# Two-layer trunk with attention, convolution, gating and product-key experts

A Trainium2 kernel in Tile, and a series of changes to it. Each change is traced through the code, then its result is given.

For each of two layers the kernel runs `mixing`, then `retrieval`, which picks 128 experts per token, then `experts`, which treats 160 tokens densely and 96 by gathered rows. Weights arrive as chunks in the order of `Src.seq`: `dma_ahead` loads them into `raw` slots, into the `hi`/`lo` slots for "aside", or into fixed arena regions for "early", and `cast_step` consumes them in that order. The modulation columns in `mods`, six groups of eight per layer, are sums of `w_ada` rows times `cact`, made by `ada_chunk` or by the steps of `pool_ada` and completed by `ada_end`. Large buffers are views of one `arena` of 128 slots of 256 fp32 columns, so many of them share bytes at different times. Tracked dependencies order the accesses to the same bytes as the code lists them.

## The inputs

The reference program's inputs, by name, type and shape:

~~~text
x: float32 [1, 256, 1024]
c: float32 [1, 1024]
rel_bias: float32 [32, 8]
w_ada: float32 [2, 1024, 6144]
b_ada: float32 [2, 6144]
norm1_g: float32 [2, 1024]
norm2_g: float32 [2, 1024]
w_in: float32 [2, 1024, 2048]
q_norm_g: float32 [2, 64]
k_norm_g: float32 [2, 64]
attn_sink: float32 [2, 8]
conv_w: float32 [2, 3, 256]
sgu_w: float32 [2, 4, 128, 128]
sgu_b: float32 [2, 4, 128]
out_norm_g: float32 [2, 1024]
w_out: float32 [2, 1024, 1024]
peer_wq: float32 [2, 1024, 2048]
peer_sub_keys: float32 [2, 8, 2, 128, 128]
peer_down: float32 [2, 16384, 1024]
peer_up: float32 [2, 16384, 1024]
~~~

## The kernel

This version passes the check below. Parts that the changes do not touch are left out, as marked.

~~~python
from collections import deque
from contextlib import ExitStack
import concourse.bass as bass
import concourse.tile as tile
from concourse import mybir
from concourse._compat import with_exitstack
from concourse.masks import make_identity
F32 = mybir.dt.float32
F32R = mybir.dt.float32r
F16 = mybir.dt.float16
U32 = mybir.dt.uint32
AF = mybir.ActivationFunctionType
OP = mybir.AluOpType
AX = mybir.AxisListType
P = 128
DEPTH = 2
S = 256
DC = 8
D = 1024
EPS = 1e-6
GATE_SCALE = 2.0 ** 14
NEG_FILL = -3.4028234663852886e38
V_ADA, V_N1, V_N2, V_OG, V_SINK, V_CONV, V_QG, V_KG, NVEC = 0, 48, 56, 64, 72, 80, 86, 87, 88
SH1, SC1, G1, SH2, SC2, G2 = (8 * i for i in range(6))
NP = 64
RAW = 7
AHEAD = 300
GROUPS = ("q0", "q1", "kv", "sv", "cc", "ch", "cb", "su")
IN_ORDER = ('q0', 'q1', 'kv', 'sv', 'cc', 'ch', 'cb', 'su')
WHOLE_IN = ((0, 1, 2, 3, 4, 5, 6, 7, 8, 9, 10, 11, 12, 13, 14, 15), (0, 1))
WHOLE_PQ = (0, 1)
WHOLE_OUT = ((4, 5), ())
OUT_ORDER = ((4, 5, 1, 0, 2, 6, 7, 3), (4, 5, 0, 3, 2, 1, 6, 7))
PLAN0 = ((5, 'qk_sums'), (7, 'k_norm lg01'), (8, 'exp sm01'), (9, 'v_tok lg00 sm00'), (10, 'lg10 lg11'), (11, 'pt01 pt00 cz'), (12, 'sm11 inv0 sm10 sg'), (13, 'pt10 pt11 pv0 inv1 ao0'), (14, 'cy as0 gs4 pv1 an0'), (15, 'gn4 mix'), (16, 'ao1 as1 sqrt'), (18, 'an1'), (19, 'gs6'), (20, 'gn6'))
PLAN1 = ((5, 'qk_sums k_norm'), (6, 'v_tok'), (7, 'lg10 exp'), (8, 'lg01 lg00 sm00'), (10, 'lg11'), (11, 'sm01 cz'), (12, 'sg'), (13, 'pt00 pt01 sm10 pv0'), (14, 'inv0 ao0 cy pt10'), (15, 'sm11 pt11 inv1 gs4 pv1 as0 ao1 gn4 mix'), (16, 'as1 an0'), (17, 'an1 sqrt'), (20, 'gs6 gn6'))
G_LAST = 124
OUT_AT = (3, 5, 6, 7)
DENSE = (160, 160)
QUEUE_LAG = 4
PICKS_LAG = 2
WHERE_LAG = 4
SETS_LAG = (0, 6, 11)
SETS_KNOWN = 17
D_FIRST = 8
DOT_SLOW = 0.3
DOT_RATE = (0.9, 0.92)
RETIRE = 9
AHEAD_AT = (8, 12, 16, 36, 40, 44, 48, 52, 56, 60, 64, 68, 100, 28, 32)
KEPT = 100
POOL_AT = ((0, 4), (104, 108))
FLUSH = 6
AHEAD_FIRST = 4
ASIDES_AT = ((20,) * 6 + (60, 72), ())
ASIDES_UP = (4, 60)
F_FIRST = 4
F_LAST = 124
HELD = 2
FILL = 1.5
FILL_DOWN = (2.2, 2.1)
EARLY = (112, 116, 96, 100, 64, 68)
SUMS_AT = 5
def token_sets(n):
    out, off = [], 0
    for m in (64, 32, 16, 8):
        if n & m:
            out.append((off, m))
            off += m
    assert off == n and len(out) <= 3
    return out
@with_exitstack
def hybrid_trunk(ctx: ExitStack, tc: tile.TileContext, x_in, c_in, vec_in, w_ada, w_in, w_out, w_pq,
                 keys, down, down_rows, up, rel_bias, sgu_w, sgu_b, out):
    nc = tc.nc
    consts = ctx.enter_context(tc.tile_pool(name="consts", bufs=1))
    stream = ctx.enter_context(tc.tile_pool(name="stream", bufs=1))
    work = ctx.enter_context(tc.tile_pool(name="work", bufs=1))
    psum = ctx.enter_context(tc.tile_pool(name="psum", bufs=1, space=bass.MemoryType.PSUM))
    dram = ctx.enter_context(tc.tile_pool(name="dram", bufs=1, space=bass.MemoryType.DRAM))
    ident = consts.tile([P, P], F32, name="ident")
    make_identity(nc, ident)
    ones = consts.tile([P, 1], F32, name="ones")
    nc.vector.memset(ones, 1.0)
    bdiag = consts.tile([P, P], F32, name="bdiag")
# ... lines 84 to 86 left out
    centre = consts.tile([P, P], F32, name="centre")
    nc.vector.scalar_tensor_tensor(centre, bdiag, -1.0 / 64, ident, op0=OP.mult, op1=OP.add)
    eps = consts.tile([P, 1], F32, name="eps")
    nc.vector.memset(eps, EPS)
    spare = consts.tile([P, 1], F32, name="spare")
    iota2 = consts.tile([P, P, 2], F16, name="iota2")
    nc.gpsimd.iota(iota2, pattern=[[1, P], [0, 2]], base=0, channel_multiplier=0,
                   allow_small_or_imprecise_dtypes=True)
    iota16 = consts.tile([P, 16, 16], F16, name="iota16")
    nc.gpsimd.iota(iota16, pattern=[[1, 16], [0, 16]], base=0, channel_multiplier=0,
                   allow_small_or_imprecise_dtypes=True)
    vec = consts.tile([P, DEPTH, NVEC], F32, name="vec")
    nc.scalar.dma_start(vec, vec_in)
    arena = consts.tile([P, 128, S], F32, name="arena")
    flat = arena.rearrange("p a b -> p (a b)")
    picks = consts.tile([P, S // 4, 2, 4], F16, name="picks")
    parts = consts.tile([P, 2, S], F32, name="parts")
    chosen = consts.tile([P, 2, P], F32, name="chosen")
    pairs = consts.tile([P, 2, S - min(DENSE)], F32, name="pairs")
    fold = [consts.tile([P, S - t], F32, name=f"fold{n}") for n, t in enumerate(DENSE)]
# ... lines 107 to 110 left out
    x_dram = dram.tile([P, DC * S], F32, name="x_dram")
    def region(at, *shape):
        n = 1
        for s in shape:
            n *= s
        v = flat[:, at:at + n]
        if len(shape) == 2:
            v = v.rearrange("p (a b) -> p a b", b=shape[1])
        elif len(shape) == 3:
            v = v.rearrange("p (a b c) -> p a b c", b=shape[1], c=shape[2])
        return v
    X = region(56 * S, DC, S)
    R_P = region(0, 16, S)
    R_KN = region(16 * S, 1, S)
    R_SQ = region(17 * S, 5, S)
    R_HF = region(104 * S, DC, S)
    R_U = region(104 * S, DC, S + 1)
    R_M = region(112 * S, DC, S)
    R_RX = region(100 * S, 4, P)
    R_RB = region(96 * S, 2, 512)
    R_VT = region(23 * S, 2, P)
    R_Z = region(24 * S, 2, S + 2)
    R_CV = region(27 * S, 2, S)
    R_Y = region(29 * S, DC, S)
    R_YS = region(37 * S, DC, S)
    R_BIAS = region(45 * S, 8, S)
    R_SW = region(53 * S, 4, P)
    R_SB = region(55 * S, 2, P)
    R_L0 = region(64 * S, 8, P)
    R_L1 = region(68 * S, 8, S)
    R_PT = region(76 * S, 6, 4 * P)
    R_VN = region(88 * S, 2, 256)
    R_MX = region(92 * S, 2, S)
    R_H = region(37 * S, DC, S)
    R_QT = region(64 * S, 16, S)
    R_ON = [region(at * S, D).bitcast(F16).rearrange("p (k c) -> p k c", k=4) for at in (112, 116)]
    assert max(DENSE) * P <= 88 * S
    R_HX = region(88 * S, DC, S)
    SLOTS_OPEN = [region(at * S, D) for at in (96, 104)]
    SLOTS_UP = [region(at * S, D) for at in (88, 92, 112, 116)]
    R_S = region(20 * S, 2, 16, P)
    R_KEYS = region(96 * S, 16, P)
    R_CAND = region(96 * S, 8, 80)
    R_OH = region(104 * S, 4, S).rearrange("p a b -> p (a b)").bitcast(F16).rearrange(
        "p (h i k) -> p h i k", h=8, i=16)
    R_TE = region(64 * S, 16, S).rearrange("p a b -> p (a b)").bitcast(F16).rearrange(
        "p (b h j i k) -> p b h j i k", b=2, h=8, j=2, i=16)
    R_TS = region(112 * S, 2, 8 * 32)
    R_TI = region(114 * S, 2, 8 * 32)
    R_SCR = region(116 * S, 2, 256)
    R_PK = region(118 * S, 10, P)
    jobs = deque()
    ready = deque()
    raws = {}
    cact = region(123 * S, 4, S).rearrange("p a b -> p (a b)")
    nc.sync.dma_start(cact, bass.AP(tensor=c_in.tensor, offset=c_in.offset, ap=[[0, P], [1, D]]))
    nc.sync.dma_start(X, x_in)
    nc.scalar.activation(cact, cact, AF.Silu)
    class Src:
        credit = 0.0
# ... lines 171 to 173 left out
        later = []
        aside = 0
        asides = deque()
        limits = []
        starts = []
        ring = []
    def dma_ahead(upto):
        while Src.loaded < min(upto, len(Src.seq)):
            kind, src, raw = Src.seq[Src.loaded]
            if kind == "aside":
                raw = stream.tile([P, D], F32, name="aside", tag=("hi", "lo")[Src.aside % 2], bufs=3)
                Src.aside += 1
            elif kind != "early":
                raw = stream.tile([P, D], F32, name="raw", tag="raw", bufs=RAW)
            if kind == "second":
                Src.later.append((Src.loaded, raw, src))
            else:
                nc.sync.dma_start(raw, src)
            raws[Src.loaded] = raw
            Src.loaded += 1
    fills = deque(), deque()
    def run_fill(budget):
        Src.credit = min(budget, Src.credit + budget)
        while (fills[0] or fills[1]) and Src.credit > 0:
            cost, fn = (fills[1] or fills[0]).popleft()
            fn()
            Src.credit -= cost
    def pool_ada(layer, groups, buffers, shared=0):
        jobs = [8 * g + p for g in groups for p in range(8)]
        bufs = [region(at * S, D) for at in buffers]
        def load(n):
            if n < len(jobs):
                nc.gpsimd.dma_start(bufs[n % len(bufs)], w_ada[layer, jobs[n]])
        def step(n):
            if n == 0:
                for m in range(len(bufs)):
                    load(m)
            raw, col = bufs[n % len(bufs)], jobs[n]
            if n % 2 < shared:
                nc.vector.scalar_tensor_tensor(raw, raw, 1.0, cact, op0=OP.mult, op1=OP.mult,
                                               accum_out=mods[layer][:, col:col + 1])
            else:
                nc.gpsimd.tensor_tensor(raw, raw, cact, op=OP.mult)
                nc.scalar.activation(raw, raw, AF.Copy, accum_out=mods[layer][:, col:col + 1])
            load(n + len(bufs))
        def finish():
            for g in groups:
                ada_end(layer, 8 * g + 7, 8)
        return [lambda n=n: step(n) for n in range(len(jobs))], finish
    def ada_chunk(layer, col, raw):
        nc.vector.scalar_tensor_tensor(raw, raw, 1.0, cact, op0=OP.mult, op1=OP.mult,
                                            accum_out=mods[layer][:, col:col + 1])
        n = 8
        if layer == 0 and col < G1:
            n = 1
        ada_end(layer, col, n)
    def ada_end(layer, col, n):
        if (col + 1) % n == 0:
            lo = col + 1 - n
            m = mods[layer][:, lo:lo + n]
            nc.vector.tensor_add(m, m, vec[:, layer, V_ADA + lo:V_ADA + lo + n])
            if lo // 8 in (SC1 // 8, SC2 // 8):
                at = lo % 8 + (V_N1 if lo // 8 == SC1 // 8 else V_N2)
                nc.vector.scalar_tensor_tensor(m, m, 1.0, vec[:, layer, at:at + n], op0=OP.add, op1=OP.mult)
    def load_more(k):
        while Src.loaded < min([len(Src.seq)] + Src.limits) and (Src.ring[Src.loaded + 1] == Src.ring[Src.loaded]
                                             or Src.ring[Src.loaded] <= Src.ring[k + 1] + RAW - 2):
            dma_ahead(Src.loaded + 1)
    def cast_step(late=None):
# ... lines 243 to 248 left out
        kind, _, arg = Src.seq[k]
        raw = raws.pop(k)
        Src.cast += 1
        if kind == "aside":
            Src.asides.append((k, lambda: ada_chunk(arg[0], arg[1], raw)))
        elif kind == "ada":
            ada_chunk(arg[0], arg[1], raw)
        elif kind in ("whole", "early", "second"):
            ready.append((raw, None))
        else:
            hi = stream.tile([P, D], F32R, name="hi", tag="hi", bufs=3)
            lo = stream.tile([P, D], F32R, name="lo", tag="lo", bufs=3)
            def low():
                if arg is None:
                    nc.vector.tensor_sub(lo, raw, hi.bitcast(F32))
                else:
                    nc.vector.scalar_tensor_tensor(lo, raw, arg, hi.bitcast(F32), op0=OP.mult,
                                                   op1=OP.subtract)
            with tc.high_priority(offset=AHEAD):
                if arg is None:
                    nc.scalar.copy(hi, raw)
                else:
                    nc.scalar.activation(hi, raw, AF.Copy, scale=arg)
                if late is None:
                    low()
                else:
# ... lines 275 to 278 left out
    def run_aside(least=4):
        if Src.asides and Src.asides[0][0] <= Src.cast - least:
            Src.asides.popleft()[1]()
    def run_late(late):
        while late:
            late.pop(0)()
    def next_chunk(ahead=2, late=None):
        while len(ready) < 1 + ahead and cast_step(late):
            pass
        return ready.popleft()
    mods = [consts.tile([P, 48], F32, name=f"mod{i}") for i in range(DEPTH)]
    def ada(layer, groups, kind="ada"):
        return [(kind, w_ada[layer, p], (layer, p)) for g in groups for p in range(8 * g, 8 * g + 8)]
    def mix(a, b, first=0, last=None):
        last = len(a) if last is None else last
        o, used = list(a[:first]), 0
        for n, t in enumerate(a[first:]):
            o.append(t)
            want = min(len(b), len(b) * (n + 1) // max(1, last - first))
            o += b[used:want]
            used = want
        return o + b[used:]
    def mats(src, layer, n, kind="mat"):
        return [(kind, src[layer, p], None) for p in range(n)]
    seq = []
    for layer in range(DEPTH):
        body = [("whole" if n in WHOLE_IN[layer] else "mat", w_in[layer, n], None) for n in range(16)]
        tail = [("whole" if k in WHOLE_OUT[layer] else "mat", w_out[layer, k], vec[:, layer, V_OG + k:V_OG + k + 1])
                for k in OUT_ORDER[layer]]
        if layer == 0:
            first = []
            for d in range(DC):
                first += [("ada", w_ada[0, o + d], (0, o + d)) for o in (SC1, SH1)]
            head = [("early", b[1], region(at * S, 4, S).rearrange("p a b -> p (a b)"))
                    for b, at in zip(body, EARLY)]
            n = len(head)
            body = head + body[n:]
            body = first[:2] + body[:n] + first[2:] + mix(body[n:], ada(0, [2, 3, 4]))
        body += tail
        seq += body + [("whole" if n in WHOLE_PQ else "mat", w_pq[layer, n], None) for n in range(16)]
        dn, un = ([t if n % 2 else ("second", *t[1:]) for n, t in enumerate(mats(w, layer, 128, "whole"))]
                  for w in (down, up))
        for n, at in enumerate(AHEAD_AT):
            dn[AHEAD_FIRST + n] = ("early", dn[AHEAD_FIRST + n][1], region(at * S, D))
        aside = ada(0, [5], "aside") + ada(1, [2], "aside")
        for n, at in reversed(tuple(enumerate(ASIDES_AT[layer]))):
            dn.insert(at, aside[n])
        if layer + 1 < DEPTH:
            un = mix(un, aside[len(ASIDES_AT[layer]):], *ASIDES_UP)
        Src.starts.append(len(seq))
        seq += dn + un
    Src.seq = seq
    for t in seq:
        Src.ring.append(Src.ring[-1] + was if Src.ring else 0)
        was = t[0] not in ("early", "aside")
    Src.ring.append(Src.ring[-1] + was)
    dma_ahead(RAW)
    def products(dst, w, cols, k, start, stop, **kw):
        hi, lo = w
        if lo is None:
            nc.tensor.matmul(dst, hi[:, cols], k[0], start=start, stop=stop, **kw)
            return
# ... lines 341 to 343 left out
    def part(w, whole, d):
        return (whole[:, d, :],) if w[1] is None else (hh[:, 0, d, :S], hh[:, 1, d, :S])
    def chunk_mm(dst, w, n=S, x=R_HF):
        for d in range(DC):
            products(dst[:, :n], w, slice(d * P, (d + 1) * P), [k[:, :n] for k in part(w, x, d)], d == 0,
                     d == DC - 1)
    def bank(tag, bufs):
        return psum.tile([P, 512], F32, name=tag, tag=tag, bufs=bufs)
    def rstd(dst, ss, n):
        nc.scalar.activation(dst, ss, AF.Sqrt, scale=1.0 / n, bias=eps)
        nc.vector.reciprocal(dst, dst)
    def spread(r):
        ps = bank("g", 2)
        for b in range(2):
            nc.tensor.matmul(ps[:, b * P:(b + 1) * P], r[:, b:b + 1].to_broadcast([P, P]), ident,
                             start=True, stop=True)
        return ps
    def preload(func, after):
        nc.scalar.activation(spare, after, func, scale=0.0, bias=eps)
    def updates(acc, mod, g):
        return [lambda d=d: nc.vector.scalar_tensor_tensor(
            X[:, d, :], acc[d // 2][:, (d % 2) * S:(d % 2 + 1) * S], mod[:, g + d:g + d + 1], X[:, d, :],
            op0=OP.mult, op1=OP.add) for d in range(DC)]
    def sums(ss, d, last):
        for b in range(2):
            nc.tensor.matmul(ss[:, b:b + 1], R_YS[:, d, b * P:(b + 1) * P], ones[:, 0:1],
                             start=(d == 0 and b == 0), stop=last, skip_group_check=True)
    def inv_rms(ss):
        r = work.tile([P, 2], F32, name="rn", tag="rn", bufs=2)
        rstd(r, ss[:, :2], D)
        return spread(r)[:, :S]
    def scaled(dst, mod, sc, sh, rs, d):
        nc.vector.scalar_tensor_tensor(R_H[:, d, :], X[:, d, :], mod[:, sc + d:sc + d + 1], rs,
                                       op0=OP.mult, op1=OP.mult)
        nc.scalar.activation(dst, R_H[:, d, :], AF.Identity, bias=mod[:, sh + d:sh + d + 1])
# ... lines 379 to 389 left out
    def bridge(layer, sc, sh, update, late):
# ... lines 391 to 395 left out
        def square(d):
            if d < 6:
                nc.scalar.activation(R_YS[:, d, :], X[:, d, :], AF.Square)
            else:
                nc.vector.tensor_mul(R_YS[:, d, :], X[:, d, :], X[:, d, :])
        def join(d):
            nc.vector.tensor_add(R_YS[:, d % 2, :], R_YS[:, d % 2, :], R_YS[:, d, :])
        def multiply(d):
            for j in range(2):
                nc.tensor.matmul(ps[j][:, :S + 1], w[j][:, d * P:(d + 1) * P], R_U[:, d, :], start=(d == 0),
                                 stop=(d == DC - 1))
# ... lines 407 to 421 left out
        r = work.tile([P, 2], F32, name="rn", tag="rn", bufs=2)
# ... lines 423 to 427 left out
        shift = work.tile([P, 2], F32, name="shift", tag="shift", bufs=2)
        y = R_M[:, 1:3, :]
        def outputs():
            nc.scalar.copy(R_M[:, 3, :], rs)
            for j in range(2):
                nc.scalar.copy(shift[:, j:j + 1], ps[j][:, S:S + 1])
                nc.vector.tensor_mul(y[:, j, :], ps[j][:, :S], R_M[:, 3, :])
            return y, shift
        def scale(d):
            nc.vector.tensor_mul(R_H[:, d:d + 2, :], R_U[:, d:d + 2, :S], rs[:, None, :].to_broadcast([P, 2, S]))
        def make(d):
            nc.scalar.activation(hh[:, 0, d, :S], R_H[:, d, :], AF.Identity, bias=mod[:, sh + d:sh + d + 1])
        def low(d):
            nc.vector.scalar_tensor_tensor(hh[:, 1, d, :S], R_H[:, d, :], mod[:, sh + d:sh + d + 1],
                                           hh[:, 0, d, :S].bitcast(F32), op0=OP.add, op1=OP.subtract)
# ... lines 443 to 459 left out
        return outputs, second_pair
    def first_chunks(ps, steps):
        n = 2 * len(ps)
        w = [next_chunk(ahead=0) for _ in range(n)]
# ... lines 464 to 477 left out
    def tables_rest(layer):
# ... lines 479 to 481 left out
        qg = work.tile([P, 1], F32, name="qg", tag="qg", bufs=1)
        nc.vector.tensor_scalar(qg, vec[:, layer, V_QG:V_QG + 1], 0.125, None, op0=OP.mult)
        return qg
    def other_form(layer):
        if layer == 0 and len(WHOLE_IN[0]) < 16:
            for d in range(0, DC, 2):
                nc.scalar.copy(hh[:, 0, d:d + 2, :S], R_HF[:, d:d + 2, :])
                nc.vector.tensor_sub(hh[:, 1, d:d + 2, :S], R_HF[:, d:d + 2, :], hh[:, 0, d:d + 2, :S].bitcast(F32))
    def mixing(layer, qg, update=None, late=None):
        mod = mods[layer]
        def first_q(y, shift):
            b = work.tile([P, 2], F32, name="sq", tag="sq", bufs=1)
            nc.vector.tensor_scalar(b, shift, qg, None, op0=OP.mult)
            for j in range(2):
                nc.scalar.activation(R_P[:, j, :], y[:, j, :], AF.Identity, scale=qg, bias=b[:, j:j + 1])
                nc.scalar.activation(R_SQ[:, j, :], y[:, j, :], AF.Square, bias=shift[:, j:j + 1])
        def evac(n, ps):
            pair = GROUPS.index(IN_ORDER[n])
            if pair < 2:
                nc.scalar.activation(R_P[:, 2 * pair:2 * pair + 2, :].rearrange("p a b -> p (a b)"), ps,
                                     AF.Copy, scale=qg)
                nc.scalar.activation(R_SQ[:, 2 * pair:2 * pair + 2, :].rearrange("p a b -> p (a b)"), ps,
                                     AF.Square)
            else:
                nc.scalar.activation(R_P[:, 2 * pair:2 * pair + 2, :].rearrange("p a b -> p (a b)"), ps,
                                     AF.Copy)
                if pair == 2:
                    nc.scalar.activation(R_SQ[:, 4, :], ps[:, :S], AF.Square)
        rq = work.tile([P, 20], F32, name="rq", tag="rq", bufs=1)
# ... lines 511 to 527 left out
        def v_tok():
            ps = bank("g", 2)
            for b in range(2):
                nc.tensor.transpose(ps[:, b * P:(b + 1) * P], R_P[:, 5, b * P:(b + 1) * P], ident)
            nc.scalar.copy(R_VT.rearrange("p a b -> p (a b)"), ps[:, :2 * P])
        ls = (R_L0, R_L1)
        ms = [work.tile([P, 4, 8], F32, name=f"m{b}", tag=f"m{b}", bufs=1) for b in range(2)]
# ... lines 535 to 593 left out
        def attn_sums(b):
# ... lines 595 to 598 left out
            r = work.tile([P, 1], F32, name="ra", tag="ra", bufs=2)
            rstd(r, ps[:, 0:1], 512)
            return r
        def whole_norm(chunks, t, r):
            for c in chunks:
                nc.vector.scalar_tensor_tensor(R_M[:, c, t], R_Y[:, c, t], vec[:, layer, V_OG + c:V_OG + c + 1],
                                               r, op0=OP.mult, op1=OP.mult)
# ... lines 606 to 619 left out
        def sgu_norm():
# ... lines 621 to 626 left out
            st = work.tile([P, 8], F32, name="st", tag="st", bufs=1)
# ... lines 628 to 655 left out
        def conv_y():
            nc.vector.tensor_mul(R_Y[:, 4:6, :], R_CV, R_P[:, 12:14, :])
        def group_sums(a):
# ... lines 659 to 664 left out
            r = work.tile([P, 2], F32, name="rg", tag="rg", bufs=2)
# ... lines 666 to 677 left out
        def chunk(n):
            if n % 2 == 0:
                bufs[n // 2] = bank("ch", 2)
            chunk_mm(bufs[n // 2][:, (n % 2) * S:(n % 2 + 1) * S], next_chunk())
        got = {}
        def keep(name, fn, *args):
            return lambda: got.__setitem__(name, fn(*args))
        tasks = {
            "qk_sums": qk_sums, "v_tok": v_tok, "k_norm": k_norm, "sg": sgu_norm, "mix": sgu_mix,
            "exp": lambda: preload(AF.Exp, R_KN[:, 0, 0:1]),
            "sqrt": lambda: preload(AF.Sqrt, ms[1][:, 3, 7:8]),
# ... lines 689 to 702 left out
        def run_tasks(at):
            for name in plan.get(at, ()):
                tasks[name]()
# ... lines 706 to 712 left out
        else:
            first = 4
            outputs, second_pair = bridge(layer, SC1, SH1, update, late)
            ps = bank("acc", 4)
            second_pair(ps)
            first_q(*outputs())
            manual.close()
            evac(1, ps)
        other_form(layer)
        steps, finish = pool_ada(1, [3, 4], POOL_AT[1], 1) if layer else ([], None)
        for n in range(2, 16):
            for step in steps[len(steps) * (n - 2) // 14:len(steps) * (n - 1) // 14]:
                step()
            if n >= first:
                chunk(n)
                if n % 2 == 1:
                    evac(n // 2, bufs[n // 2])
            run_tasks(n)
        run_tasks(16)
        acc = [bank("acc", 4) for _ in range(4)]
        late = []
        for n, k in enumerate(OUT_ORDER[layer]):
            if n == 4:
                nc.gpsimd.dma_start(R_KEYS, keys[layer])
                if finish is not None:
                    finish()
            if n < 7:
                w = next_chunk()
            else:
                manual.enter_context(tc.manual_schedule())
                w = next_chunk()
                cast_step()
                cast_step(late)
            for d in range(DC):
                products(acc[d // 2][:, (d % 2) * S:(d % 2 + 1) * S], w, slice(d * P, (d + 1) * P),
# ... lines 748 to 752 left out
    def retrieval(layer, update, late):
        known.clear()
        T = DENSE[layer]
        def top16(items):
            for s, v, ix, scr in items:
                nc.vector.max(out=v[:, :8], in_=s)
            for s, v, ix, scr in items:
                nc.vector.max_index(out=ix[:, :8], in_max=v[:, :8], in_values=s)
            for s, v, ix, scr in items:
                nc.vector.match_replace(out=scr, in_to_replace=v[:, :8], in_values=s, imm_value=NEG_FILL)
            for s, v, ix, scr in items:
                nc.vector.max(out=v[:, 8:], in_=scr)
            for s, v, ix, scr in items:
                nc.vector.max_index(out=ix[:, 8:], in_max=v[:, 8:], in_values=scr)
        def top_keys(b, hps):
            top16([(R_S[:, b, hp, :], R_TS[:, b, hp * 16:(hp + 1) * 16],
                    R_TI[:, b, hp * 16:(hp + 1) * 16].bitcast(U32), R_SCR[:, hp % 2, :P]) for hp in hps])
        best = R_PK[:, 0, :]
        pos = R_PK[:, 1, :]
        rank = R_PK[:, 2, :].bitcast(F16).rearrange("p (j n) -> p j n", j=2)
        tmp = R_PK[:, 3:6, :]
        sel = R_PK[:, 6:9, :]
        red = R_PK[:, 9, :]
        def expand(b, h):
            t = R_TI[:, b, h * 32:(h + 1) * 32].bitcast(U32).rearrange("p (j i) -> p j i", j=2)
            nc.gpsimd.tensor_copy(R_TE[:, b, h], t[:, :, :, None].to_broadcast([P, 2, 16, 16]))
        narrowed = region(99 * S, P).bitcast(F16).rearrange("p (h j i) -> p h j i", h=8, j=2)
        def narrow():
            nc.vector.tensor_copy(narrowed.rearrange("p h j i -> p (h j i)"), R_TI[:, 0].bitcast(U32))
        def cand(b):
            ts = R_TS[:, b].rearrange("p (h j k) -> p h j k", h=8, j=2)
            nc.vector.tensor_tensor(R_CAND[:, :, 0:16], ts[:, :, 0, 0:1].to_broadcast([P, 8, 16]),
                                    ts[:, :, 1, :], op=OP.add)
            nc.vector.tensor_tensor(R_CAND[:, :, 16:72].rearrange("p h (i k) -> p h i k", i=7),
                                    ts[:, :, 0, 1:8][:, :, :, None].to_broadcast([P, 8, 7, 8]),
                                    ts[:, :, 1, 0:8][:, :, None, :].to_broadcast([P, 8, 7, 8]), op=OP.add)
            nc.vector.tensor_tensor(R_CAND[:, :, 72:80], ts[:, :, 0, 8:16],
                                    ts[:, :, 1, 0:1].to_broadcast([P, 8, 8]), op=OP.add)
        def top_cand(hs):
            top16([(R_CAND[:, h, :], best[:, h * 16:(h + 1) * 16], pos[:, h * 16:(h + 1) * 16].bitcast(U32),
                    R_SCR[:, h % 2, h // 2 % 2 * P:h // 2 % 2 * P + 80]) for h in hs])
        def ranks():
# ... lines 795 to 798 left out
            p = tmp[:, 1, :]
            nc.vector.tensor_scalar(u, u, 1.0, 0.0, op0=OP.subtract, op1=OP.max)
            nc.vector.scalar_tensor_tensor(u, p, 64.0, u, op0=OP.subtract, op1=OP.max)
            nc.vector.tensor_copy(rank[:, 0], u)
            g = tmp[:, 2, :]
            nc.vector.tensor_scalar(g, p, 15.5, -8.0, op0=OP.is_gt, op1=OP.mult)
            nc.vector.scalar_tensor_tensor(u, u, 1.0, g, op0=OP.add, op1=OP.mult)
            nc.vector.tensor_add(u, u, p)
            nc.vector.tensor_scalar(rank[:, 1], u, 0.0, None, op0=OP.max)
        def match(j):
            r = rank[:, j].rearrange("p (h k) -> p h k", h=8)
            nc.vector.tensor_tensor(R_OH, r[:, :, None, :].to_broadcast([P, 8, 16, 16]),
                                    iota16[:, None, :, :].to_broadcast([P, 8, 16, 16]), op=OP.is_equal)
        def times(b, j):
            index = R_TE[:, 1, :, j] if b else narrowed[:, :, j, :, None].to_broadcast([P, 8, 16, 16])
            nc.vector.tensor_tensor(R_OH, R_OH, index, op=OP.mult)
        def total(j):
            for n in (8, 4, 2):
                nc.vector.tensor_add(R_OH[:, :, :n], R_OH[:, :, :n], R_OH[:, :, n:2 * n])
            nc.vector.tensor_add(sel[:, j, :].rearrange("p (h k) -> p h k", h=8), R_OH[:, :, 0], R_OH[:, :, 1])
        def exponents():
            bv = best.rearrange("p (h k) -> p h k", h=8)
            g = sel[:, 2, :].rearrange("p (h k) -> p h k", h=8)
            nc.vector.tensor_sub(g, bv, bv[:, :, 0:1].to_broadcast([P, 8, 16]))
            nc.scalar.activation(sel[:, 2, :], sel[:, 2, :], AF.Exp)
        def gate():
            g = sel[:, 2, :].rearrange("p (h k) -> p h k", h=8)
            nc.vector.tensor_reduce(red[:, :8], g, op=OP.add, axis=AX.X)
            nc.vector.reciprocal(red[:, :8], red[:, :8])
            nc.vector.tensor_mul(g, g, red[:, :8][:, :, None].to_broadcast([P, 8, 16]))
        def choose():
            nc.vector.scalar_tensor_tensor(chosen[:, 0, :], sel[:, 1, :], float(P), sel[:, 0, :], op0=OP.mult,
                                           op1=OP.add)
            nc.vector.tensor_copy(chosen[:, 1, :], sel[:, 2, :])
# ... lines 833 to 868 left out
        for d in range(DC):
            nc.scalar.activation(R_HX[:, d, :], R_H[:, d, :], AF.Identity, bias=shifts[:, d:d + 1])
        Src.limits = [Src.starts[layer] + AHEAD_FIRST + n for n in (10, 13)]
        steps, finish = pool_ada(1, [0, 1] if layer == 0 else [5], POOL_AT[0])
        for pair in range(1, 8):
            for step in steps[len(steps) * (pair - 1) // 7:len(steps) * pair // 7]:
                step()
            if pair == 7:
                finish()
            if pair > 1:
                ps = bank("ch", 2)
# ... lines 880 to 910 left out
    def experts(layer, rest):
        T = DENSE[layer]
        TS = S - T
        SETS = token_sets(TS)
        NG = T // 4
        acts = flat[:, :P * T].rearrange("p (i t) -> p i t", t=T)
        R_WHERE, R_DOTS = (region(127 * S, 2, TS)[:, n, :] for n in range(2))
        onehots = {}
        spots = work.tile([P, 4, D], F32, name="spots", tag="hh", bufs=1)
        R_DX = R_SUM = [spots[:, n, :] for n in range(len(SETS))]
        R_DROW = spots[:, 3, :]
        beyond = [region(at * S, D) for at in (80, 84) if at * S >= P * T]
        passing = []
        free = deque([spots[:, n, :] for n in range(len(SETS), 3)] + [region(108 * S, D)] + beyond)
        held = {}
        known_to = [0]
        retired = []
        def release(row):
            if not any(row is r for r in retired):
                free.append(row)
        def dot_rows():
            for half in range(2):
                ps = bank("g", 2)
# ... lines 934 to 936 left out
        def dot_spread(s):
            off, n = SETS[s]
            for h in range(P // n):
                nc.gpsimd.dma_start(R_DX[s][h * n:(h + 1) * n, :], R_DROW[off:off + n, :])
        def spread_picks(s):
            off, n = SETS[s]
            for h in range(P // n):
                nc.gpsimd.dma_start(pairs[h * n:(h + 1) * n, :, off:off + n],
                                    chosen[T - P + off:T - P + off + n, :, h * n:(h + 1) * n])
        def where(s):
            off, n = SETS[s]
            nc.vector.tensor_scalar(R_WHERE[:, off:off + n].bitcast(U32), pairs[:, 0, off:off + n],
                                    float(layer * P * P), None, op0=OP.add)
        def fetch():
            while free and len(held) < min(2 * TS, known_to[0]):
                n = len(held)
                k = n % TS
                held[n] = free.popleft()
                nc.gpsimd.indirect_dma_start(
                    out=held[n], out_offset=None, in_=rows if n >= TS else down_rows[:, :],
                    in_offset=bass.IndirectOffsetOnAxis(ap=R_WHERE[:, k:k + 1].bitcast(U32), axis=0))
        def which(k):
            s = [off <= k < off + n for off, n in SETS].index(True)
            return s, k == SETS[s][0]
        def dot(k):
            row = held[k]
            nc.vector.scalar_tensor_tensor(row, row, 1.0, R_DX[which(k)[0]], op0=OP.mult, op1=OP.mult,
                                           accum_out=R_DOTS[:, k:k + 1])
            release(row)
            fetch()
        def dot_acts(lo, hi):
            nc.scalar.activation(R_DOTS[:, lo:hi], R_DOTS[:, lo:hi], AF.Gelu)
            nc.vector.tensor_mul(R_DOTS[:, lo:hi], R_DOTS[:, lo:hi], pairs[:, 1, lo:hi])
        def add_row(k):
            row, w = held[TS + k], R_DOTS[:, k:k + 1]
            s, first = which(k)
            if first:
                nc.vector.tensor_scalar(R_SUM[s], row, w, None, op0=OP.mult)
            else:
                nc.vector.scalar_tensor_tensor(R_SUM[s], row, w, R_SUM[s], op0=OP.mult, op1=OP.add)
            free.append(row)
            fetch()
        def compare(g):
# ... lines 980 to 1009 left out
        def gate_use(g, ps, done):
            v = ps.rearrange("p (t i) -> p i t", t=4)
            a = acts[:, :, 4 * g:4 * g + 4]
            if done < 128:
                nc.scalar.activation(a[:, done:], v[:, done:], AF.Copy, scale=1.0 / GATE_SCALE)
            if done:
                nc.vector.scalar_tensor_tensor(a[:, :done], a[:, :done], 1.0 / GATE_SCALE, v[:, :done],
                                               op0=OP.mult, op1=OP.mult)
# ... lines 1018 to 1027 left out
        def act_use(pair, tmp, tdone):
            if tmp is not None:
                i = 2 * pair
                a = acts[:, i:i + 2, :tdone]
                nc.vector.tensor_mul(a, a, tmp[:, :, :tdone])
        rows = up.rearrange("l j i c -> (l j i) c")
        def combine(layer, late, dotted):
            qg = None
            jobs = [(0, k) for k in range(dotted, TS)] + [(1, k) for k in range(TS)]
# ... lines 1037 to 1039 left out
            def add(i, d, u):
                nc.tensor.matmul(acc[d // 2][:, (d % 2) * S:(d % 2) * S + T], u[:, d * P:(d + 1) * P], acts[:, i, :],
                                 start=i == 0 and d % 2 == 0, stop=i == 127, skip_group_check=True)
            def folds(d):
                for s, (off, n) in enumerate(SETS):
                    at = (d % 2) * S + T + off
                    nc.tensor.matmul(acc[d // 2][:, at:at + n], R_SUM[s][:, d * P:(d + 1) * P], fold[layer][:, off:off + n],
                                     start=False, stop=True, skip_group_check=True)
# ... lines 1048 to 1094 left out
        waiting = []
        pend = deque()
        start = None
        for i in range(128):
# ... lines 1099 to 1111 left out
            while compared:
                factors(compared.pop(0))
            if make and made < NG:
                compare(made)
                compared.append(made)
# ... lines 1117 to 1122 left out
            if i == 4:
                dot_spread(0)
            if start is None:
                run_fill(FILL_DOWN[layer] if begin is None else FILL_DOWN[layer] - 1.2 * DOT_SLOW)
            if known:
                known_at.append((i + PICKS_LAG, known.pop()))
                if begin is None:
                    begin = i
                    spread_picks(0)
            while known_at and known_at[0][0] <= i:
                known_at.pop(0)[1]()
                shown += 1
            if start is None and shown == 2:
                start = i + 1
                for g in range(2):
                    compare(g)
                    compared.append(g)
                made = 2
                sent = 0
                free.extend(SLOTS_OPEN)
            elif start is not None and i >= start + FLUSH:
                want = min(NG, -(-NG * (i - FLUSH + 1 - start) // (G_LAST - FLUSH - start)))
                if want < NG and i % 2:
                    want = sent
                while sent < want and not waiting:
                    waiting.append((sent, gate_mm(sent)))
                    sent += 1
                    make = True
            if not retired and begin is not None and len(fills[0]) <= RETIRE:
                retired.extend(passing)
                for row in [row for row in free if any(row is r for r in passing)]:
                    free.remove(row)
            n = i - AHEAD_FIRST
            if 0 <= n < len(AHEAD_AT) and AHEAD_AT[n] >= 28:
                assert not retired
                free.append(region(AHEAD_AT[n] * S, D))
                if AHEAD_AT[n] != KEPT:
                    passing.append(free[-1])
                fetch()
            if begin is not None:
                if i == begin + WHERE_LAG:
                    where(0)
                    known_to[0] = SETS[0][1]
                    fetch()
                for s in range(1, len(SETS)):
                    if i == begin + SETS_LAG[s]:
                        spread_picks(s)
                        dot_spread(s)
                if i == begin + SETS_KNOWN:
                    for s in range(1, len(SETS)):
                        where(s)
                    known_to[0] = 2 * TS
                    free.append(R_DROW)
                    fetch()
                if i >= begin + D_FIRST:
                    due += DOT_SLOW if start is None else DOT_RATE[layer]
                if start is not None and i < start + FLUSH:
                    left = [k for k in held if k >= dotted and any(held[k] is r for r in passing)]
                    due = max(due, min(max(left) + 1, dotted + 2) if left else 0)
                    assert not left or i < start + FLUSH - 1 or max(left) < due
                while dotted < min(TS, int(due), len(held)):
                    dot(dotted)
                    dotted += 1
                    if dotted == TS:
                        dot_acts(0, TS)
            if start is not None and i % 4 == 3:
                run_aside()
        while pend:
            act_use(*pend.popleft())
        while waiting:
            g, gp = waiting.pop(0)
            gate_use(g, gp, 128)
        assert made == sent == NG
        if dotted < TS:
            dot_acts(0, dotted)
        late = []
        update, qg = combine(layer, late, dotted)
        return update, late, qg
    def split_halves():
        return work.tile([P, 2, DC, S], F32R, name="hh", tag="hh", bufs=1)
    manual = ExitStack()
    update, late, qg = None, None, None
    for layer in range(DEPTH):
# ... lines 1206 to 1209 left out
    for d in range(DC):
        update[d]()
        if d in OUT_AT:
            at = max([0] + [n + 1 for n in OUT_AT if n < d])
            nc.sync.dma_start(out[:, at:d + 1, :], X[:, at:d + 1, :])
    manual.close()
def _t5_buckets():
    import numpy as np
    n = np.arange(256)
    large = np.floor(np.log(np.maximum(n, 1) / 16.0) / np.log(128 / 16.0) * 16 + 1e-9).astype(np.int64) + 16
    return np.where(n < 16, n, np.minimum(large, 31))
def kernel(**inputs):
# ... lines 1222 to 1226 left out
    L = DEPTH
    def cols(v):
        return v.reshape(v.shape[0], -1, P).transpose(0, 2, 1)
# ... lines 1230 to 1233 left out
    cb, cc, ch = (np.arange(768 + 256 * i, 1024 + 256 * i) for i in range(3))
    groups = dict(zip(GROUPS, (q_perm[:256], q_perm[256:], np.arange(512, 768), sv, cc, ch, cb, su)))
    in_perm = np.concatenate([groups[g] for g in IN_ORDER])
    def tiles(w):
        k, n = w.shape[1:]
        return np.ascontiguousarray(
            w.reshape(L, DC, P, n // P, P).transpose(0, 3, 2, 1, 4)).reshape(L, n // P, P, D)
# ... lines 1241 to 1271 left out
    args = [nc.dram_tensor(k, v.shape, mybir.dt.from_np(v.dtype), kind="ExternalInput").ap()
            for k, v in arrays.items()]
    args.append(nc.dram_tensor("out_t", (P, DC, S), F32, kind="ExternalOutput").ap())
# ... lines 1275 to 1280 left out
~~~

## The check

Each version is built for the chip and then run in the instruction-level simulator with its race detector on. The run must end, and the outputs must be finite and agree with the reference within bounds. A version can fail by a data race (a PSUM bank conflict among them), a semaphore race, a deadlock, NaN or inf, wrong values, a read of memory that it has not written, or a refusal by the build. The simulator fills memory that was never written with NaN and refuses most reads of bytes that still belong to an earlier tile. Tile gives a tile its slot at its first write; tiles of one tag take their slots in the order in which the code first writes them, while other ready work may be reordered; a deadlock over slots is found when the kernel is built.

## Change 1, to the kernel above

~~~diff
--- before.py
+++ after.py
@@ -320,7 +320,7 @@
                   for w in (down, up))
         for n, at in enumerate(AHEAD_AT):
             dn[AHEAD_FIRST + n] = ("early", dn[AHEAD_FIRST + n][1], region(at * S, D))
-        aside = ada(0, [5], "aside") + ada(1, [2], "aside")
+        aside = ada(1, [2, 4], "aside")
         for n, at in reversed(tuple(enumerate(ASIDES_AT[layer]))):
             dn.insert(at, aside[n])
         if layer + 1 < DEPTH:
~~~

The list `aside` now carries layer 1's groups 2 and 4 in place of layer 0's group 5 and layer 1's group 2. Two things are to be checked: whether every column of `mods[0]` from `G2` on is written before the layer 0 updates read it, and whether the group 4 columns of `mods[1]` hold one complete sum with its bias added once, given `pool_ada(1, [3, 4], ...)`.

`Src.seq` takes layer 0's modulation from three sources: `first`, which uses the offsets `SC1` and `SH1`, then `ada(0, [2, 3, 4])`, then `aside`. The first two cover columns 0 to 39 of `mods[0]`. `aside` now names layer 1 only, and both call sites of `pool_ada` pass layer 1. `G2` is 8 * 5 = 40, so columns 40 to 47 receive neither an `accum_out` nor an `ada_end`, and `consts.tile([P, 48], F32, name=f"mod{i}")` fills nothing. Layer 0's expert updates read `mod[:, g + d:g + d + 1]` with `g` at 40, so the first of them reads a column that was never written.

Group 4 of `mods[1]` is computed twice. Its eight "aside" entries are mixed into layer 0's `un`; layer 1's `pool_ada` steps then write columns 32 to 39 afresh, since `accum_out` stores a sum and does not add to the column. `finish()` adds the bias once to those new sums. That place is redundant but correct, and the kernel breaks earlier, at layer 0's columns.

Verdict: it reads memory that it has not written, or goes out of bounds.

Result: the version read memory that it had not written, or went out of bounds.

~~~text
RuntimeError: Attempt to read data for sbuf tensor mod0_106 (id: 22) accessed memory that's uninitialized
~~~

## Change 2, to the kernel above

~~~diff
--- before.py
+++ after.py
@@ -719,7 +719,7 @@
             manual.close()
             evac(1, ps)
         other_form(layer)
-        steps, finish = pool_ada(1, [3, 4], POOL_AT[1], 1) if layer else ([], None)
+        steps, finish = pool_ada(1, [3], POOL_AT[1]) if layer else ([], None)
         for n in range(2, 16):
             for step in steps[len(steps) * (n - 2) // 14:len(steps) * (n - 1) // 14]:
                 step()
~~~

Layer 1's call of `pool_ada` in `mixing` now covers group 3 alone and leaves `shared` at 0, so all its products go to GpSimd and its sums to ScalarE. Two things are to be checked: whether each buffer of `POOL_AT[1]` is reloaded only after its sum has been taken, and whether all columns of `mods[1]` that layer 1 reads, those from `SC2` included, are written beforehand.

The buffers are slots 104 and 108, and `jobs` holds eight columns, 24 to 31. Step n multiplies in place on GpSimd, then `nc.scalar.activation(raw, raw, AF.Copy, accum_out=...)` reads the product, and only after that does the code call `load(n + len(bufs))` for the same buffer. The tracked dependency puts the DMA's write behind that read, and `if n < len(jobs)` ends the loads. The slice bound `len(steps) * (n - 1) // 14` is 8 at n = 15, so all eight steps run. The reloading is in order.

The writers of `mods[1]` are `pool_ada(1, [0, 1] ...)` in layer 0's `retrieval`, `ada(1, [2], "aside")`, this call for group 3, and `[5]` in layer 1's `retrieval`. `finish` loops over `groups`, so it calls `ada_end(1, 31, 8)` alone. Columns 32 to 39 have lost both their sum and their `ada_end`. They are the scale from `SC2` that layer 1's `retrieval` needs for its normalised input, and the tile was never filled. That read meets unwritten memory.

Verdict: it reads memory that it has not written, or goes out of bounds.

Result: the version read memory that it had not written, or went out of bounds.

~~~text
RuntimeError: Attempt to read data for sbuf tensor mod1_107 (id: 23) accessed memory that's uninitialized
~~~

## Change 3, to the kernel above

~~~diff
--- before.py
+++ after.py
@@ -1140,8 +1140,8 @@
                 made = 2
                 sent = 0
                 free.extend(SLOTS_OPEN)
-            elif start is not None and i >= start + FLUSH:
-                want = min(NG, -(-NG * (i - FLUSH + 1 - start) // (G_LAST - FLUSH - start)))
+            elif start is not None and i >= start + 4:
+                want = min(NG, -(-NG * (i - 3 - start) // (G_LAST - 4 - start)))
                 if want < NG and i % 2:
                     want = sent
                 while sent < want and not waiting:
@@ -1152,13 +1152,6 @@
                 retired.extend(passing)
                 for row in [row for row in free if any(row is r for r in passing)]:
                     free.remove(row)
-            n = i - AHEAD_FIRST
-            if 0 <= n < len(AHEAD_AT) and AHEAD_AT[n] >= 28:
-                assert not retired
-                free.append(region(AHEAD_AT[n] * S, D))
-                if AHEAD_AT[n] != KEPT:
-                    passing.append(free[-1])
-                fetch()
             if begin is not None:
                 if i == begin + WHERE_LAG:
                     where(0)
@@ -1176,10 +1169,10 @@
                     fetch()
                 if i >= begin + D_FIRST:
                     due += DOT_SLOW if start is None else DOT_RATE[layer]
-                if start is not None and i < start + FLUSH:
+                if start is not None and i < start + 4:
                     left = [k for k in held if k >= dotted and any(held[k] is r for r in passing)]
-                    due = max(due, min(max(left) + 1, dotted + 2) if left else 0)
-                    assert not left or i < start + FLUSH - 1 or max(left) < due
+                    due = max(due, min(max(left) + 1, dotted + 3) if left else 0)
+                    assert not left or i < start + 3 or max(left) < due
                 while dotted < min(TS, int(due), len(held)):
                     dot(dotted)
                     dotted += 1
~~~

The gate products start four steps after `start` instead of `FLUSH`, the flush limits follow, and slots of `AHEAD_AT` are no longer added to `free` and `passing`. Two things are to be checked: whether the rows left in `free` let `fetch()` fill `held` ahead of every `dot` and `add_row`, and whether the new `want` brings `sent` and `made` to `NG` within the loop.

`TS` is 256 - 160 = 96 and `token_sets(96)` gives two sets, so `free` starts with four rows: `spots[:, 2, :]` and slots 108, 80 and 84. `R_DROW` and `SLOTS_OPEN` join later. Each `dot` and `add_row` returns its row and calls `fetch()`, and `jobs` follows the index order of `held`. After m of them `held` reaches at least m + 4 entries or its cap, and the loop's own bound `len(held)` covers the cap. `passing` stays empty, so nothing is retired and `left` is empty. `acts` fills slots 0 to 79, and no gathered row lies there for the earlier gate writes to overwrite. The "early" chunks of `down`, all but the one at slot 100, lie there too, but they are due by i = 18. The version it starts from passes `assert not retired` at that step with `passing` filled, so `begin` is then unset or `fills[0]` is still longer than `RETIRE`, and the work that `start` waits for is not done.

`NG` is 40. With x = i - start and L = 120 - start, the new quota 40(x - 3)/L is at least the old 40(x - 5)/(L - 2) while x ≤ L + 3, which means i ≤ 123; both equal 40 at i = 123. The parity rule, the single gate per step through `not waiting`, and `make = True` are unchanged. No group is sent later than in the version it starts from, so `assert made == sent == NG` holds.

Verdict: it passes the check.

Result: the version passed the check.

## Change 4, to the kernel above

~~~diff
--- before.py
+++ after.py
@@ -46,7 +46,7 @@
 DOT_RATE = (0.9, 0.92)
 RETIRE = 9
 AHEAD_AT = (8, 12, 16, 36, 40, 44, 48, 52, 56, 60, 64, 68, 100, 28, 32)
-KEPT = 100
+PASSING = (36, 40, 44, 48, 52, 56, 60, 64, 68, 28, 32)
 POOL_AT = ((0, 4), (104, 108))
 FLUSH = 6
 AHEAD_FIRST = 4
@@ -198,7 +198,7 @@
             cost, fn = (fills[1] or fills[0]).popleft()
             fn()
             Src.credit -= cost
-    def pool_ada(layer, groups, buffers, shared=0):
+    def pool_ada(layer, groups, buffers):
         jobs = [8 * g + p for g in groups for p in range(8)]
         bufs = [region(at * S, D) for at in buffers]
         def load(n):
@@ -209,12 +209,8 @@
                 for m in range(len(bufs)):
                     load(m)
             raw, col = bufs[n % len(bufs)], jobs[n]
-            if n % 2 < shared:
-                nc.vector.scalar_tensor_tensor(raw, raw, 1.0, cact, op0=OP.mult, op1=OP.mult,
-                                               accum_out=mods[layer][:, col:col + 1])
-            else:
-                nc.gpsimd.tensor_tensor(raw, raw, cact, op=OP.mult)
-                nc.scalar.activation(raw, raw, AF.Copy, accum_out=mods[layer][:, col:col + 1])
+            nc.gpsimd.tensor_tensor(raw, raw, cact, op=OP.mult)
+            nc.scalar.activation(raw, raw, AF.Copy, accum_out=mods[layer][:, col:col + 1])
             load(n + len(bufs))
         def finish():
             for g in groups:
@@ -314,13 +310,15 @@
             n = len(head)
             body = head + body[n:]
             body = first[:2] + body[:n] + first[2:] + mix(body[n:], ada(0, [2, 3, 4]))
-        body += tail
+            body += mix(tail[:6], ada(0, [5])) + tail[6:]
+        else:
+            body += tail
         seq += body + [("whole" if n in WHOLE_PQ else "mat", w_pq[layer, n], None) for n in range(16)]
         dn, un = ([t if n % 2 else ("second", *t[1:]) for n, t in enumerate(mats(w, layer, 128, "whole"))]
                   for w in (down, up))
         for n, at in enumerate(AHEAD_AT):
             dn[AHEAD_FIRST + n] = ("early", dn[AHEAD_FIRST + n][1], region(at * S, D))
-        aside = ada(0, [5], "aside") + ada(1, [2], "aside")
+        aside = ada(1, [2, 4], "aside")
         for n, at in reversed(tuple(enumerate(ASIDES_AT[layer]))):
             dn.insert(at, aside[n])
         if layer + 1 < DEPTH:
@@ -719,7 +717,7 @@
             manual.close()
             evac(1, ps)
         other_form(layer)
-        steps, finish = pool_ada(1, [3, 4], POOL_AT[1], 1) if layer else ([], None)
+        steps, finish = pool_ada(1, [3], POOL_AT[1]) if layer else ([], None)
         for n in range(2, 16):
             for step in steps[len(steps) * (n - 2) // 14:len(steps) * (n - 1) // 14]:
                 step()
@@ -1152,13 +1150,6 @@
                 retired.extend(passing)
                 for row in [row for row in free if any(row is r for r in passing)]:
                     free.remove(row)
-            n = i - AHEAD_FIRST
-            if 0 <= n < len(AHEAD_AT) and AHEAD_AT[n] >= 28:
-                assert not retired
-                free.append(region(AHEAD_AT[n] * S, D))
-                if AHEAD_AT[n] != KEPT:
-                    passing.append(free[-1])
-                fetch()
             if begin is not None:
                 if i == begin + WHERE_LAG:
                     where(0)
@@ -1193,6 +1184,7 @@
             g, gp = waiting.pop(0)
             gate_use(g, gp, 128)
         assert made == sent == NG
+        print('layer', layer, 'begin', begin, 'start', start, 'dotted', dotted, 'held', len(held))
         if dotted < TS:
             dot_acts(0, dotted)
         late = []
~~~

Layer 0's group 5 moves into the output chunks, layer 1's group 4 into `aside`, `pool_ada` loses `shared`, `AHEAD_AT` slots no longer join `free`, and a `print` is added. Two things are to be checked: whether each group of `mods` is still computed and finished before its use, and whether the smaller `free` supplies a row for every entry of `held` that `dot` and `add_row` read.

`mix(tail[:6], ada(0, [5]))` has placed 1, 2, 4, 5, 6 and 8 entries after the first six output chunks. `cast_step` thus runs `ada_chunk` for columns 40 to 47 of `mods[0]`, with `ada_end` at 47, before it reaches `tail[6]`, and layer 0's expert updates come later. These entries take `raw` slots counted by `Src.ring`, as those of `ada(0, [2, 3, 4])` do. `aside` keeps 16 entries at the same positions: group 2 of layer 1 takes the eight in `dn`, and group 4 the eight in `un` that group 2 had. Group 4 is read in layer 1's `retrieval`, after the mixing that needs group 2. Group 3 gets eight steps for n = 2 to 15, then `finish()`; groups 0, 1 and 5 keep their calls in `retrieval`. No call passes `shared` any more.

`free` starts with four rows, `spots[:, 2, :]` and slots 108, 80 and 84, and `passing` stays empty. Every `dot` and `add_row` returns its row and calls `fetch()`, so after m of them `held` has at least m + 4 entries or its cap, and `dotted` is bounded by `len(held)`. `jobs` takes the rest in index order. Each read finds its row.

Verdict: it passes the check.

Result: the version passed the check.

## Change 5, to the kernel above

~~~diff
--- before.py
+++ after.py
@@ -209,12 +209,8 @@
                 for m in range(len(bufs)):
                     load(m)
             raw, col = bufs[n % len(bufs)], jobs[n]
-            if n % 2 < shared:
-                nc.vector.scalar_tensor_tensor(raw, raw, 1.0, cact, op0=OP.mult, op1=OP.mult,
-                                               accum_out=mods[layer][:, col:col + 1])
-            else:
-                nc.gpsimd.tensor_tensor(raw, raw, cact, op=OP.mult)
-                nc.scalar.activation(raw, raw, AF.Copy, accum_out=mods[layer][:, col:col + 1])
+            nc.gpsimd.tensor_tensor(raw, raw, cact, op=OP.mult)
+            nc.scalar.activation(raw, raw, AF.Copy, accum_out=mods[layer][:, col:col + 1])
             load(n + len(bufs))
         def finish():
             for g in groups:
@@ -314,7 +310,9 @@
             n = len(head)
             body = head + body[n:]
             body = first[:2] + body[:n] + first[2:] + mix(body[n:], ada(0, [2, 3, 4]))
-        body += tail
+            body += mix(tail[:6], ada(0, [5])) + tail[6:]
+        else:
+            body += tail
         seq += body + [("whole" if n in WHOLE_PQ else "mat", w_pq[layer, n], None) for n in range(16)]
         dn, un = ([t if n % 2 else ("second", *t[1:]) for n, t in enumerate(mats(w, layer, 128, "whole"))]
                   for w in (down, up))
~~~

Every `pool_ada` step now multiplies on GpSimd and sums on ScalarE, and layer 0's group 5 is also mixed into the output chunks while its `aside` entries stay. Two things are to be checked: whether the second computation of the `G2` columns of `mods[0]` replaces the first completely before they are read, and whether the added chunks keep `next_chunk`, `cast_step` and the `raw` slots in step.

The first computation of columns 40 to 47 of `mods[0]` now lies in layer 0's output chunks, the second in the eight "aside" entries of `dn`. Inserting in `reversed` order leaves these in column order, and `Src.asides` is popped from the left, so column 47 comes last. `accum_out` stores a sum: every other column receives one without a fill before it. Each old value is therefore replaced, and `ada_end` at column 47 adds the bias once to eight fresh sums. The entries keep the places they had as sole writer, ahead of layer 0's expert updates, so the replacement is complete.

`mix` puts all eight "ada" entries before `tail[6]`. `cast_step` consumes such an entry without appending to `ready`, and `next_chunk` loops until `ready` holds three, so `w` is still the next output chunk; the call at n = 4 has passed them all, before `manual_schedule`. `Src.ring` counts them, and `Src.ring[k + 1] + RAW - 2` admits an ordinal at most six past chunk k, which fits seven `raw` slots. In `pool_ada` each reload still follows the ScalarE read of its buffer.

Verdict: it passes the check.

Result: the version passed the check.
